# A change to a kernel

A Trainium2 kernel in raw Bass. Each change is traced through the code before it is run; then its result is given, and at the end why.

## The inputs

From the reference program:

~~~python
D_MODEL = 1024
BATCH = 1
SEQ = 256
DEPTH = 2
DEC_BATCH = 8
DEC_SEQ = 4
PAST_LEN = 1024
PAGE_SIZE = 128
N_A_LAYERS = DEPTH // 2
N_B_LAYERS = DEPTH - N_A_LAYERS
N_DENSE = (DEPTH + 1) // 2
N_MOE = DEPTH // 2
A_HEADS = 8
A_DQK = D_MODEL // (2 * A_HEADS)
A_DV = D_MODEL // A_HEADS
A_CHUNK = 64
GATE_CAP = 15.0
A_PROJ = A_HEADS * (2 * A_DQK + 2 * A_DV + 2)
B_HEADS = 8
Q_LORA = 384
KV_LORA = 256
NOPE_DIM = 128
ROPE_DIM = 64
B_DV = 128
ROPE_THETA = 10000.0
Q_BLOCK = 128
SOFTMAX_SCALE = (NOPE_DIM + ROPE_DIM) ** -0.5
D_FF = 2752
N_EXPERTS = 8
TOP_K = 2
D_FF_EXPERT = 3584
EPS = 1e-6
kernel_name = "yoco_mlstm_mla_moe_step"
~~~

The reference program's inputs, by name, type and shape:

~~~text
x_prompt: float32 [1, 256, 1024]
x_sample: float32 [8, 4, 1024]
state_C: float32 [1, 8, 8, 64, 128]
state_n: float32 [1, 8, 8, 64]
state_m: float32 [1, 8, 8]
cache_ckv: float32 [80, 128, 256]
cache_krope: float32 [80, 128, 64]
page_table: int32 [8, 8]
g_norm_a: float32 [1, 1024]
w_in_a: float32 [1, 1024, 3088]
b_gate_a: float32 [1, 16]
g_head_a: float32 [1, 8, 128]
w_out_a: float32 [1, 1024, 1024]
g_kv: float32 [1024]
w_dkv: float32 [1024, 320]
g_ckv: float32 [256]
w_uk: float32 [256, 8, 128]
w_uv: float32 [256, 8, 128]
g_norm_b: float32 [1, 1024]
w_dq: float32 [1, 1024, 384]
g_q: float32 [1, 384]
w_uq: float32 [1, 384, 1536]
w_o_b: float32 [1, 1024, 1024]
g_ffn_d: float32 [1, 1024]
w_gate_d: float32 [1, 1024, 2752]
w_up_d: float32 [1, 1024, 2752]
w_down_d: float32 [1, 2752, 1024]
g_ffn_m: float32 [1, 1024]
w_router: float32 [1, 1024, 8]
w_gate_m: float32 [1, 8, 1024, 3584]
w_up_m: float32 [1, 8, 1024, 3584]
w_down_m: float32 [1, 8, 3584, 1024]
g_final: float32 [1024]
~~~

## The kernel

This version passes the check below. Parts that the changes do not touch are left out, as marked.

~~~python
from contextlib import ExitStack
import concourse.bass as bass
from concourse import mybir
# ... lines 4 to 9 stand in the diff
TP = 256
NB, NS = 8, 4
TS = NB * NS
T = TP + TS
TOK = [(0, P, 0), (P, P, 1), (TP, TS, 2)]
# ... lines 15 to 18 left out
NOPE, ROPE = 128, 64
CKV = 256
CT = CKV // P
# ... lines 22 to 29 left out
FLAST = FF - (FT - 1) * P
E = 8
FE = 3584
CW = 512
CE = FE // CW
# ... lines 35 to 40 stand in the diff
ITEMS = E + EXTRA
GAINS = [("g_norm_a", DC), ("g_head_a", H), ("g_ffn_d", DC), ("g_kv", DC), ("g_norm_b", DC), ("g_ffn_m", DC),
         ("g_ckv", CT), ("g_q", QT)]
G0, GROWS = {}, 0
for _name, _rows in GAINS:
# ... lines 46 to 49 left out
MCONSTS = [("tri", P), ("iota", P), ("eidx", 2 * E), ("kbase", 2 * E), ("valid", 3)]
C0, CCOLS = {}, 0
for _name, _cols in CONSTS:
    C0[_name] = (CCOLS, _cols)
    CCOLS += _cols
M0, MCOLS = {}, 0
# ... lines 56 to 61 stand in the diff
    ALU = mybir.AluOpType
    ACT = mybir.ActivationFunctionType
    AX = mybir.AxisListType
    with ExitStack() as ctx:
        ctx.enter_context(nc.allow_non_contiguous_dma(reason="state vectors and gate biases: a few KiB in all"))
        def sb(name, shape, dt=F32):
# ... lines 68 to 74 stand in the diff
        gT = sb("gT", [P, GROWS])
        wg = sb("wg", [P, DC, 2 * H])
        cols = sb("cols", [P, 16])
# ... lines 78 to 84 stand in the diff
        def c(name, rows=P):
            a, n = C0[name]
# ... lines 87 to 93 stand in the diff
            n = 1
            for d in dims:
                n *= d
            v = arena[0:rows, at:at + n]
            if len(dims) == 2:
                return v.rearrange("p (a b) -> p a b", a=dims[0])
            if len(dims) == 3:
                return v.rearrange("p (a b d) -> p a b d", a=dims[0], b=dims[1])
            return v
        ident, ones = c("ident"), c("ones")
        xtok = area(0, 3, D)
# ... lines 105 to 145 left out
        ukT = area(11040, H, CKV)
        ctk = [area(13248 + 2560 * k, NPG, CKV) for k in range(2)]
        crk = [area(13248 + 2560 * k + NPG * CKV, NPG, ROPE) for k in range(2)]
        acc_sq = area(0, DC, T)
        def stdv(k):
# ... lines 151 to 159 stand in the diff
        gfin = area(11296, D)
        sl = [area(12320, CW), area(12832, CW)]
        rt = area(13344, 1600)
        lg, mk, gt, pos = (rt[:, 24 * k:24 * (k + 1)].rearrange("p (a b) -> p a b", a=3) for k in range(4))
        oh1, oh2, top = (rt[:, 96 + 24 * k:120 + 24 * k].rearrange("p (a b) -> p a b", a=3) for k in range(3))
# ... lines 165 to 170 left out
        nf = rt[:, 352:360]
        p48 = rt[:, 360:408].rearrange("p (a b) -> p a b", a=3)
        idu = sb("idu", [P, 3, 8], U32)
        names = """ld_const ld_x ld_gain ld_tiny ld_wg ld_state ld_ac ld_pages ld_wr ld_gf
            gt_full gt_ready bg_ready x_full x_ready sq_ready ss_full std_ready xn_ready
            ga_full ga_free gd_full gd_free gates_full lf_ready rows_ready uT_full uT_ready e_ready
            qe_ready inter_full inter_tok inter_ready s_full D_made exp_done W_made nd_full em_done h_made kd_made
            st_full st_free hsq_ready hss_full hstd_ready y_ready stored
            ckv_raw ckv_ready kr_ready cq_raw cq_ready ss2_full std2_ready sq2_ready
# ... lines 180 to 190 stand in the diff
            return w[:, c0:c0 + n].rearrange("(c p) n -> p c n", p=P)
        def chunk(name, w, c0, n):
            k = w.shape[0] // P
            chunks.append((name, [(k, n, 0, P, rows_of(w, c0, n))]))
# ... lines 195 to 197 left out
        for n in range(2):
            chunk(f"o{n}", w_in, 2 * hq + hv + n * CW, CW)
        for n in range(2):
            chunk(f"v{n}", w_in, 2 * hq + n * CW, CW)
        for n in range(2):
            chunk(f"out{n}", w_out, n * CW, CW)
        FCH = [(n * CW, min(CW, FF - n * CW)) for n in range((FF + CW - 1) // CW)]
# ... lines 205 to 218 left out
        chunk("uv", i["w_uv"].rearrange("c h n -> c (h n)"), 0, hv)
        for n in range(2):
            chunk(f"wo{n}", i["w_o_b"][0], n * CW, CW)
        NPRE = len(chunks)
        CH = {name: n for n, (name, _) in enumerate(chunks)}
        arrive, slot_sum = [], [0] * SLOTS
        for n, (_, parts) in enumerate(chunks):
            slot_sum[n % SLOTS] += 16 * len(parts)
            arrive.append(slot_sum[n % SLOTS])
        release = {}
# ... lines 229 to 242 stand in the diff
            n_ga, n_gd = [0], [0]
            def arrived(name):
                pe.wait_ge(w_full[CH[name] % SLOTS], arrive[CH[name]])
            def out_a():
# ... lines 247 to 255 left out
            def done_a(ins, last_of=None):
                ins.then_inc(S["ga_full"], 1)
                if last_of:
                    release[CH[last_of]] = (S["ga_full"], n_ga[0])
            def done_d(ins, last_of=None):
                ins.then_inc(S["gd_full"], 1)
                if last_of:
                    release[CH[last_of]] = (S["gd_full"], n_gd[0])
            def product(o, pairs):
                for n, (w, x) in enumerate(pairs):
                    ins = pe.matmul(o, w, x, start=(n == 0), stop=(n == len(pairs) - 1))
                return ins
            def sum_squares(k, chunks_, sq, first):
                if k:
                    pe.wait_ge(S["std_ready"], k)
                for m in range(chunks_):
                    pe.wait_ge(S["sq_ready"], first + m + 1)
# ... lines 273 to 288 left out
            w = wview("k0", DC, CW)
# ... lines 290 to 298 left out
            product(bank[4][0:H, 0:T], [(wg[:, k, 0:H], xn[:, k, :]) for k in range(DC)])
            product(bank[5][0:H, 0:T], [(wg[:, k, H:2 * H], xn[:, k, :]) for k in range(DC)]).then_inc(S["gates_full"], 1)
            arrived("q0")
            w = wview("q0", DC, CW)
            for m in range(HP):
                o = out_a()
                ins = product(o[:, 0:T], [(w[:, k, m * P:(m + 1) * P], xn[:, k, :]) for k in range(DC)])
                done_a(ins, "q0" if m == HP - 1 else None)
            for m in range(DC):
                name = f"o{m // 4}"
                arrived(name)
                w = wview(name, DC, CW)
                o = out_a()
                ins = product(o[:, 0:T], [(w[:, k, (m % 4) * P:(m % 4 + 1) * P], xn[:, k, :]) for k in range(DC)])
                done_a(ins, name if m % 4 == 3 else None)
            for n in range(2):
                name = f"v{n}"
                arrived(name)
                w = wview(name, DC, CW)
                for t0, tn, tt in TOK:
                    o = out_d()
                    ins = product(o[0:tn, :], [(xn[:, k, t0:t0 + tn], w[:, k, :]) for k in range(DC)])
# ... lines 321 to 366 left out
            def attend(h):
                if h:
                    pe.wait_ge(S["h_made"], h)
                pe.matmul(bank[4][:, 0:T], ident[0:H, h:h + 1].to_broadcast([H, P]), rA, start=True,
                          stop=True).then_inc(S["m_full"], 1)
# ... lines 372 to 492 left out
            def up_q(h):
# ... lines 494 to 500 left out
                ins = product(o[0:ROPE, 0:T], [(w[:, k, a + NOPE:a + NOPE + ROPE], cq[:, k, :]) for k in range(QT)])
# ... lines 502 to 549 left out
            def cache_transposes(b):
                pe.wait_ge(ck_full[b % 2], 16 * 2 * NPG * (b // 2 + 1))
                for g in range(6):
# ... lines 553 to 555 left out
                    part, half = g // 2, g % 2
                    for pg in range(4):
                        page = half * 4 + pg
                        src = ctk[b % 2][:, page, part * P:(part + 1) * P] if part < CT else crk[b % 2][:, page, :]
                        rows = P if part < CT else ROPE
                        ins = pe.transpose(bank[n % 2][0:rows, pg * P:(pg + 1) * P], src, ident)
# ... lines 562 to 610 left out
            arrived("uv")
            w = wview("uv", CT, hv)
            for h in range(H):
                o = out_d()
                product(o[:, TP:T].rearrange("p (b s) -> p b s", s=NS),
                        [(w[:, k, h * DV:(h + 1) * DV], qls[:, k, :, h * NS:(h + 1) * NS]) for k in range(CT)])
                ins = product(o[:, 0:TP], [(w[:, k, h * DV:(h + 1) * DV], qlat[:, k, h, :]) for k in range(CT)])
                done_d(ins, "uv" if h == H - 1 else None)
            heads_out = n_gd[0]
            for m in range(DC):
                name = f"wo{m // 4}"
                arrived(name)
                w = wview(name, DC, CW)
# ... lines 624 to 632 left out
            for t0, tn, tt in TOK:
                ins = product(bank[4][0:tn, tt * E:(tt + 1) * E], [(xn[:, k, t0:t0 + tn], wg[:, k, 0:E]) for k in range(DC)])
            ins.then_inc(S["lg_full"], 1)
            for src in (xn, xT):
                for t0, tn, tt in TOK:
                    for half in range(2):
                        o = out_d()
                        for q in range(4):
                            ins = pe.transpose(o[0:tn, q * P:(q + 1) * P], src[:, half * 4 + q, t0:t0 + tn], ident)
# ... lines 642 to 644 left out
            pe.wait_ge(S["ld_gf"], 32)
            tri = mc("tri")
            for t0, tn, tt in TOK:
                ins = product(bank[4][:, 32 + tt * E:32 + (tt + 1) * E],
                              [(ones, mk[:, s, :]) for s in range(tt)] + [(tri, mk[:, tt, :])])
            ins = product(bank[4][:, 64:64 + E], [(ones, mk[:, s, :]) for s in range(3)])
            ins.then_inc(S["rank_full"], 1)
            def gather(half):
                for q in range(4):
                    m = half * 4 + q
                    for t0, tn, tt in TOK:
                        ins = pe.matmul(bank[6 + half][:, q * P:(q + 1) * P], xtk[0:tn, tt, m * P:(m + 1) * P],
                                        Pm[0:tn, tt, :], start=(tt == 0), stop=(tt == 2))
                ins.then_inc(S["misc_full"], 1)
            pe.wait_ge(S["p_made"], 1)
            gather(0)
            gather(1)
# ... lines 662 to 683 stand in the diff
                    for q in range(KD):
# ... lines 685 to 700 stand in the diff
                free(0)
                for t0, tn, tt in TOK:
                    ins = pe.transpose(bank[6][:, t0:t0 + tn], Pg[0:tn, tt, :], ident[0:tn, 0:tn])
                ins.then_inc(S["misc_full"], 1)
                for j in range(CE - 1):
                    gate(j + 1)
                    turn(j)
                    up(j + 1)
                    down(j)
                turn(CE - 1)
                pe.wait_ge(S["p_made"], it + 2)
                free(1 + CE)
                gather(0)
                down(CE - 1)
                free(2 + CE)
                gather(1)
                pe.wait_ge(S["y_free"], it + 2)
                for u, (t0, tn, tt) in enumerate(TOK):
                    for half in range(2):
                        n = 1 + CE + 2 + 2 * u + half
                        free(n)
                        pe.matmul(bank[6 + n % 2][0:tn, :], PTg[:, t0:t0 + tn], ysb[:, half * CW:(half + 1) * CW],
                                  start=True, stop=True).then_inc(S["misc_full"], 1)
        @block.vector
        def _(v):
            chain = [0]
            def link(ins):
                chain[0] += 1
                ins.then_inc(S["dchain"], 1)
                v.wait_ge(S["dchain"], chain[0])
# ... lines 731 to 737 left out
            def normalise(k, chunks_, src, gname, dst, ready, first=True, every=True):
                if first:
                    v.wait_ge(S["std_ready"], k + 1)
                    link(v.reciprocal(stdv(k), stdv(k)))
                for m in range(chunks_):
                    ins = v.scalar_tensor_tensor(out=dst[:, m, :], in0=src[:, m, :], scalar=gain(gname, m),
                                                 in1=stdv(k), op0=ALU.mult, op1=ALU.mult)
# ... lines 745 to 749 left out
            v.tensor_scalar(tiny[:, 2:4], tiny[:, 0:2], 1.0 / CAP, None, ALU.mult).then_inc(S["bg_ready"], 1)
# ... lines 751 to 763 left out
            link(v.tensor_scalar(rU, rU, CAP, None, ALU.mult))
            link(v.tensor_scalar(rE, rE, -1.0, None, ALU.mult))
# ... lines 766 to 771 left out
            link(v.tensor_tensor(rU, rU, rA, ALU.subtract))
# ... lines 773 to 776 left out
            link(v.tensor_scalar(rE[:, 0:TP], rU[:, 0:TP], rM[:, TP - 1:TP], None, ALU.subtract))
            for t in range(NS):
                link(v.tensor_tensor(step(rE, t), step(rU, t), step(rM, NS - 1), ALU.subtract))
            zt = rZ[:, 0:TS].rearrange("p (b s) -> p b s", s=NS)
            for t in range(NS):
                link(v.tensor_tensor(zt[:, :, t], m0, step(rM, t), ALU.subtract))
            link(v.tensor_tensor(rZ[:, TS:TS + NB], m0, step(rM, NS - 1), ALU.subtract))
# ... lines 784 to 786 left out
            link(v.tensor_scalar(rA, rA, -1.0, None, ALU.mult))
            v.tensor_scalar(rM, rM, -1.0, None, ALU.mult).then_inc(S["rows_ready"], 1)
# ... lines 789 to 799 left out
            v.tensor_tensor(qdiag, qT[:, :, TP:T].rearrange("p j (b s) -> p j b s", s=NS),
                            eI[:, :, :].rearrange("p j (b s) -> p j b s", s=NS), ALU.mult).then_inc(S["qe_ready"], 1)
            for t0, tn, tt in TOK:
                o = in_d()
                free_d(v.tensor_tensor(Ke[0:tn, tt, :].rearrange("p (h k) -> p h k", h=H),
                                       o[0:tn, :].rearrange("p (h k) -> p h k", h=H),
                                       uT[0:tn, tt, H:2 * H].unsqueeze(2).to_broadcast([tn, H, DK]), ALU.mult))
# ... lines 807 to 829 left out
            for h in range(H):
# ... lines 831 to 836 left out
                v.tensor_tensor(Wt[:, 0:TP + P], Dh[h % 2][:, 0:TP + P], s[:, 0:TP + P], ALU.mult)
                v.tensor_tensor(Wt[0:TS, TP + P:WM], Dh[h % 2][0:TS, TP + P:WM], s[0:TS, TP + P:WM],
                                ALU.mult).then_inc(S["W_made"], 1)
# ... lines 840 to 843 left out
                link(v.scalar_tensor_tensor(out=den, in0=den, scalar=-1.0, in1=den, op0=ALU.mult, op1=ALU.max))
                link(v.tensor_tensor(den, den, bank[4][:, 0:T], ALU.max))
                link(v.reciprocal(den, den))
                v.tensor_tensor(xn[:, h, 0:TP], bank[5][:, 0:TP], den[:, 0:TP], ALU.mult)
                link(v.tensor_tensor(inN[:, h, :], bank[5][:, TP:T], inN[:, h, :], ALU.add))
                v.tensor_tensor(xn[:, h, TP:T], inN[:, h, :], den[:, TP:T], ALU.mult).then_inc(S["h_made"], 1)
# ... lines 850 to 855 left out
            def mask_keys(b):
                v.tensor_scalar(kmb[b % 2], Ke[0:TS, 2, :], c("bsel", TS)[:, b:b + 1], None, ALU.mult).then_inc(S["kd_made"], 1)
# ... lines 858 to 873 left out
            for h in range(H):
                v.wait_ge(S["hstd_ready"], h + 1)
                link(v.reciprocal(den, bank[4 + h % 2][:, 0:T]))
                link(v.scalar_tensor_tensor(out=xn[:, h, :], in0=xn[:, h, :], scalar=gain("g_head_a", h), in1=den,
                                            op0=ALU.mult, op1=ALU.mult))
                v.tensor_tensor(oT[:, h, :], oT[:, h, :], xn[:, h, :], ALU.mult).then_inc(S["y_ready"], 1)
# ... lines 880 to 886 left out
            for f in range(FT):
# ... lines 888 to 890 left out
                free_d(v.tensor_tensor(hT[0:rows, f, :], sg[f % 2][0:rows, :], o[0:rows, 0:T], ALU.mult))
            residual()
            normalise(2, DC, xT, "g_kv", hn, "xn_ready")
            normalise(2, DC, xT, "g_norm_b", xn, "xn_ready", first=False)
# ... lines 895 to 899 left out
            def rotate(n, src):
                v.wait_ge(S["rot_full"], n)
                v.tensor_tensor(rt2, bank[4][0:ROPE, 0:T], c("sin", ROPE), ALU.mult)
                link(v.tensor_tensor(src, src, c("cos", ROPE), ALU.mult))
# ... lines 904 to 929 left out
            def softmax_max(n, s, rows, mask_at, mask):
                mx, nb = (cols[0:rows, 4 * k + n % 2:4 * k + n % 2 + 1] for k in range(2))
# ... lines 932 to 935 left out
                v.tensor_scalar(nb, mx, -SCALE, None, ALU.mult).then_inc(S["max_ready"], 1)
            def reciprocal_sum(n, rows):
                sm = cols[0:rows, 8 + n % 2:9 + n % 2]
# ... lines 939 to 947 left out
            for u, (h, q) in enumerate(units):
                keys = (q + 1) * P
                p = prob2[u % 2][:, 0:keys]
                v.tensor_scalar(p, p, reciprocal_sum(u, P), None, ALU.mult).then_inc(S["p_ready"], 1)
# ... lines 952 to 959 left out
            def cache_evac(b):
                for g in (1, 3, 5):
                    n = 6 * b + g
                    v.wait_ge(S["tp_full"], n + 1)
                    part, half = g // 2, g % 2
                    if part < CT:
                        ins = v.tensor_copy(cacheT[:, part, half * 512:(half + 1) * 512], bank[1][:, :])
                    else:
                        ins = v.tensor_copy(cacheR[:, half * 512:(half + 1) * 512], bank[1][0:ROPE, :])
# ... lines 969 to 974 left out
            for b in range(NB):
# ... lines 976 to 988 left out
                v.tensor_scalar(osb, bank[3][0:TS, 0:CKV], rs, None, ALU.mult).then_inc(S["os_ready"], 1)
# ... lines 990 to 995 left out
            for dst in (xtk, acc):
                for t0, tn, tt in TOK:
                    for half in range(2):
                        o = in_d()
                        free_d(v.tensor_copy(dst[0:tn, tt, half * CW:(half + 1) * CW], o[0:tn, :]))
            v.wait_ge(S["lg_full"], 1)
            v.wait_ge(S["ld_gf"], 32)
            link(v.memset(rt[:, 0:408], 0.0))
            link(v.tensor_copy(lg[:, 0:2, :], bank[4][:, 0:2 * E].rearrange("p (a b) -> p a b", a=2)))
            link(v.tensor_copy(lg[0:TS, 2, :], bank[4][0:TS, 2 * E:3 * E]))
# ... lines 1006 to 1009 left out
            iota8 = mc("iota")[:, 0:E].unsqueeze(1).to_broadcast([P, 3, E])
            link(v.tensor_tensor(oh1, iota8, idf[:, :, 0:1].to_broadcast([P, 3, E]), ALU.is_equal))
            link(v.tensor_tensor(oh2, iota8, idf[:, :, 1:2].to_broadcast([P, 3, E]), ALU.is_equal))
            link(v.tensor_tensor(mk, oh1, oh2, ALU.add))
            v.tensor_tensor(mk, mk, mc("valid").unsqueeze(2).to_broadcast([P, 3, E]), ALU.mult).then_inc(S["mask_ready"], 1)
            v.tensor_tensor(gk[:, :, 1:2], top[:, :, 1:2], top[:, :, 0:1], ALU.subtract).then_inc(S["mask_ready"], 1)
            v.wait_ge(S["gk_exp"], 1)
            link(v.tensor_scalar(gk[:, :, 0:1], gk[:, :, 1:2], 1.0, None, ALU.add))
            link(v.reciprocal(gk[:, :, 0:1], gk[:, :, 0:1]))
            link(v.tensor_tensor(gk[:, :, 1:2], gk[:, :, 1:2], gk[:, :, 0:1], ALU.mult))
            link(v.tensor_tensor(oh1, oh1, gk[:, :, 0:1].to_broadcast([P, 3, E]), ALU.mult))
            link(v.tensor_tensor(oh2, oh2, gk[:, :, 1:2].to_broadcast([P, 3, E]), ALU.mult))
# ... lines 1022 to 1025 left out
            link(v.tensor_tensor(pos, pos, mk, ALU.mult))
            link(v.tensor_scalar(pos, pos, -1.0, None, ALU.add))
            link(v.tensor_copy(posI[:, :, 0:E], pos))
            link(v.tensor_copy(gateI[:, :, 0:E], gt))
            def one_hots(item):
                for tt in range(3):
                    v.tensor_scalar(Pm[:, tt, :], mc("iota"), posI[:, tt, item], None, ALU.is_equal)
                    ins = v.tensor_scalar(Pg[:, tt, :], mc("iota"), posI[:, tt, item], gateI[:, tt, item],
                                          ALU.is_equal, ALU.mult)
                return ins
            one_hots(slice(0, 1)).then_inc(S["p_made"], 1)
            two = lambda a: a.unsqueeze(2).to_broadcast([P, E, 2])
# ... lines 1038 to 1043 stand in the diff
                link(v.scalar_tensor_tensor(out=sel, in0=cum, scalar=float(j), in1=fl, op0=ALU.is_equal, op1=ALU.mult))
                link(v.tensor_tensor(s16, sel, mc("eidx"), ALU.mult))
                link(v.reduce_sum(nf[:, 1 + j:2 + j], s16, AX.X))
                link(v.tensor_tensor(s16, sel, mc("kbase"), ALU.mult))
                link(v.reduce_sum(nf[:, 6:7], s16, AX.X))
                for src, dst in ((pos, posI), (gt, gateI)):
                    link(v.tensor_tensor(p48.rearrange("p a (e k) -> p a e k", k=2),
                                         src.unsqueeze(3).to_broadcast([P, 3, E, 2]),
# ... lines 1052 to 1089 stand in the diff
                        v.wait_ge(S["misc_full"], base + n + 1)
                        a = acc[0:tn, tt, half * CW:(half + 1) * CW]
                        v.tensor_tensor(a, a, bank[6 + n % 2][0:tn, :], ALU.add).then_inc(S["misc_free"], 1)
            v.memset(cols[0:1, 14:15], 0.0).then_inc(S["acc_done"], 1)
            for t0, tn, tt in TOK:
                v.wait_ge(S["fin_ss"], tt + 1)
                s = cols[0:tn, 8 + tt:9 + tt]
                link(v.reciprocal(s, s))
                v.scalar_tensor_tensor(out=acc[0:tn, tt, :], in0=acc[0:tn, tt, :], scalar=s, in1=gfin[0:tn, :],
                                       op0=ALU.mult, op1=ALU.mult).then_inc(S["fin_ready"], 1)
        @block.scalar
        def _(a):
# ... lines 1102 to 1107 left out
            def link(ins):
                n_link[0] += 1
                ins.then_inc(S["achain"], 1)
                a.wait_ge(S["achain"], n_link[0])
# ... lines 1112 to 1115 left out
            def squares(chunks_, src, dst, sem_, first):
                for m in range(chunks_):
                    a.wait_ge(S[sem_], first + m + 1)
                    a.activation(dst[:, m, :], src[:, m, :], ACT.Square).then_inc(S["sq_ready"], 1)
# ... lines 1120 to 1124 left out
            root(0, D)
# ... lines 1126 to 1131 left out
            for m in range(HP):
                o = in_a()
                a.activation(qT[:, m, :], o[:, 0:T], ACT.Copy, scale=DK ** -0.5).then_inc(S["ga_free"], 1)
# ... lines 1135 to 1142 left out
            for h in range(H):
                a.wait_ge(S["D_made"], h + 1)
                a.activation(Dh[h % 2], Dh[h % 2], ACT.Exp).then_inc(S["exp_done"], 1)
                a.wait_ge(S["m_full"], h + 1)
# ... lines 1147 to 1160 left out
            root(1, D)
            for f in range(FT):
# ... lines 1163 to 1166 left out
                a.activation(sg[f % 2][0:rows, :], o[0:rows, 0:T], ACT.Silu).then_inc(S["ga_free"], 1)
            squares(DC, xT, xn, "gd_free", GD_CKV - DC)
            root(2, D)
# ... lines 1170 to 1175 left out
            for h in range(H):
# ... lines 1177 to 1180 left out
                a.activation(qn[h % 2], o[:, 0:T], ACT.Copy).then_inc(S["ga_free"], 1)
                o = in_a()
                a.activation(rtmp[h % 2], o[0:ROPE, 0:T], ACT.Copy).then_inc(S["ga_free"], 1)
            def col(k, n, rows=P):
                return cols[0:rows, 4 * k + n % 2:4 * k + n % 2 + 1]
# ... lines 1186 to 1191 left out
            def cache_evac(b):
                for g in (0, 2, 4):
                    a.wait_ge(S["tp_full"], 6 * b + g + 1)
                    part, half = g // 2, g % 2
                    if part < CT:
                        ins = a.activation(cacheT[:, part, half * 512:(half + 1) * 512], bank[0][:, :], ACT.Copy)
                    else:
                        ins = a.activation(cacheR[:, half * 512:(half + 1) * 512], bank[0][0:ROPE, :], ACT.Copy)
# ... lines 1200 to 1206 left out
                    cache_evac(b + 1)
            squares(DC, xT, acc_sq, "gd_free", GD_MOE - DC)
            root(5, D)
            a.wait_ge(S["mask_ready"], 2)
# ... lines 1211 to 1221 stand in the diff
                link(a.activation(xtk[0:tn, tt, :], acc[0:tn, tt, :], ACT.Square, accum_out=s))
                a.activation(s, s, ACT.Sqrt, bias=c("eps", tn), scale=1.0 / D).then_inc(S["fin_ss"], 1)
        @block.gpsimd
        def _(g):
# ... lines 1226 to 1232 left out
            g.dma_start(wg[:, :, 0:E], rows_of(i["w_router"][0], 0, E)).then_inc(S["ld_wr"], 16)
# ... lines 1234 to 1244 left out
            for n, (dst_c, dst_r) in enumerate(((out[5][0], out[6][0]), (out[10], out[11]))):
                for dst, a0, a1 in ((dst_c, 0, CKV), (dst_r, CKV, CKV + ROPE)):
                    if n == 0:
                        g.dma_start(dst.rearrange("(t p) c -> p t c", p=P), ctok[:, 0:2, a0:a1]).then_inc(S["kv_stored"], 16)
                    else:
                        g.dma_start(dst.rearrange("b s c -> (b s) c"), ctok[0:TS, 2, a0:a1]).then_inc(S["kv_stored"], 16)
# ... lines 1251 to 1257 stand in the diff
            sp.dma_start(xtok[:, 0, :], i["x_prompt"][0, 0:P, :]).then_inc(S["ld_x"], 16)
            sp.dma_start(xtok[:, 1, :], i["x_prompt"][0, P:TP, :]).then_inc(S["ld_x"], 16)
            sp.dma_start(xtok[0:TS, 2, :], i["x_sample"].rearrange("b s d -> (b s) d")).then_inc(S["ld_x"], 16)
            sp.dma_start(cs[:, :], i["const"]).then_inc(S["ld_const"], 16)
            for name, rows in GAINS:
                src = i[name][0] if len(i[name].shape) > 1 else i[name]
                if len(src.shape) == 1:
                    src = src.rearrange("(r n) -> r n", n=P)
                sp.dma_start(Dh[0][G0[name]:G0[name] + rows, 0:P], src).then_inc(S["ld_gain"], 16)
            def load_cache(b):
                with sp.Fori(0, NPG) as j:
                    page = sp.value_load(pages[0:1, bass.ds(j + b * NPG, 1)], min_val=0, max_val=i["cache_ckv"].shape[0] - 1)
                    sp.dma_start(ctk[b % 2][:, bass.ds(j, 1), :],
                                 i["cache_ckv"][bass.ds(page, 1), :, :].rearrange("g p c -> p g c")).then_inc(ck_full[b % 2], 16)
                    sp.dma_start(crk[b % 2][:, bass.ds(j, 1), :],
                                 i["cache_krope"][bass.ds(page, 1), :, :].rearrange("g p c -> p g c")).then_inc(ck_full[b % 2], 16)
            for n, (name, parts) in enumerate(chunks):
                if name == "dd4":
                    sp.wait_ge(S["stored"], 16 * STORES_A)
                    sp.wait_ge(S["ld_pages"], 16)
                    load_cache(0)
                    load_cache(1)
                if n >= SLOTS:
                    sp.wait_ge(*release[n - SLOTS])
# ... lines 1282 to 1325 stand in the diff
                sp.dma_start(dst, acc[0:tn, tt, :]).then_inc(S["outs"], 16)
            sp.wait_ge(S["outs"], 48)
            sp.wait_ge(S["stored"], 16 * STORES_A)
GA_FFN = HP + DC
# ... lines 1330 to 1335 left out
def shape_constants():
# ... lines 1337 to 1340 left out
    parts = {
        "ident": np.eye(P), "ones": np.ones((P, P)), "rot": np.zeros((P, ROPE)), "bsel": np.zeros((P, NB)),
        "eps": np.full((P, 1), EPS), "one": np.ones((P, 1)),
# ... lines 1344 to 1346 left out
    parts["smask"] = np.where((x[None, :] // NS == NB - 1) & (x[None, :] % NS <= r[:, None] % NS), 0.0, NEG)
    half = ROPE // 2
    parts["rot"][half + np.arange(half), np.arange(half)] = -1.0
    parts["rot"][np.arange(half), half + np.arange(half)] = 1.0
    parts["bsel"][t, t // NS] = 1.0
    pos = np.concatenate([np.arange(TP), PAST + t % NS]).astype(f)
    inv = (f(10000.0) ** (-np.arange(half, dtype=f) / f(half))).astype(f)
    ang = (pos[:, None] * inv[None, :]).astype(f)
    for name, fn in (("cos", np.cos), ("sin", np.sin)):
        tab = fn(ang).astype(f).T
        parts[name] = np.concatenate([tab, tab, np.zeros((P - ROPE, T))])
    const = np.concatenate([parts[n] for n, _ in CONSTS], axis=1).astype(f)
    m = {
        "tri": np.where(r[:, None] <= r[None, :], 1.0, 0.0), "iota": np.tile(r, (P, 1)),
        "eidx": np.tile(np.arange(2 * E) // 2, (P, 1)), "kbase": np.tile(P * (1 + np.arange(2 * E) % 2), (P, 1)),
        "valid": np.stack([np.ones(P), np.ones(P), r < TS], axis=1),
    }
    mconst = np.concatenate([m[n] for n, _ in MCONSTS], axis=1).astype(f)
    tri = np.where(r[:, None] <= r[None, :], 0.0, NEG)
    own = np.full((P, TS), NEG)
# ... lines 1367 to 1372 left out
    return {"const": const, "mconst": mconst, "aconst": aconst}
_INS = """x_prompt x_sample state_C state_n state_m cache_ckv cache_krope page_table g_norm_a w_in_a b_gate_a g_head_a
    w_out_a g_kv w_dkv g_ckv w_uk w_uv g_norm_b w_dq g_q w_uq w_o_b g_ffn_d w_gate_d w_up_d w_down_d g_ffn_m w_router
    w_gate_m w_up_m w_down_m g_final""".split()
_OUTS = [(1, TP, D), (NB, NS, D), (1, 1, H, DK, DV), (1, 1, H, DK), (1, 1, H), (1, TP, CKV), (1, TP, ROPE),
         (1, NB, H, DK, DV), (1, NB, H, DK), (1, NB, H), (NB, NS, CKV), (NB, NS, ROPE)]
def kernel(**inputs):
# ... lines 1380 to 1385 left out
    for name, value in named.items():
        array = np.ascontiguousarray(value)
        arrays[f"in_{name}"] = array
        handles[name] = nc.dram_tensor(f"in_{name}", array.shape, mybir.dt.from_np(array.dtype), kind="ExternalInput").ap()
    outs = [nc.dram_tensor(f"out_{n}", shape, F32, kind="ExternalOutput").ap() for n, shape in enumerate(_OUTS)]
# ... lines 1391 to 1393 left out
~~~

## The check

Each version is built for the chip and then run in the instruction-level simulator with its race detector on. The run must end, and the outputs must be finite and agree with the reference within bounds. A version can fail by a data race, a semaphore race, a deadlock, NaN or inf, wrong values, a read of memory that it has not written, or a refusal by the build. The simulator fills memory that was never written with NaN and refuses most reads of bytes that still belong to an earlier tile. The race detector takes semaphore waits and drains, with what follows from them, as order. Queue order serves between TensorE's matmuls and transposes, except in the row-tile case below; on another engine it does not order a compute instruction's write after an earlier compute instruction's read, whatever the distance. It also counts as data races, when nothing orders them, two engines on one PSUM bank and 32-partition quadrant, reads included; two matmuls from different row tiles of one tiling mode into one bank and quadrant; and two Pool instructions in which different Q7 cores both read or both write the same 16 partitions, the cores being counted from each operand's start partition. A wait on an engine's compute instruction covers its earlier compute instructions. Most reads of SBUF or PSUM bytes last written under another tensor's name are refused, padding included.

## Change 1, to the kernel above

~~~diff
--- before.py
+++ after.py
@@ -4,6 +4,7 @@
 F32 = mybir.dt.float32
 I32 = mybir.dt.int32
 U32 = mybir.dt.uint32
+F32R = mybir.dt.float32r
 P = 128
 D = 1024
 DC = D // P
@@ -35,6 +36,13 @@
 KD = CW // P
 SLOTS = 7
 SLOTW = DC * CW
+ARENA = 18368
+HALFW = SLOTW // 2
+HALVES = 7
+STAGES = 3
+ORDER = [("gate", 0), ("up", 0)] + [(kind, j + (kind != "down")) for j in range(CE - 1) for kind in ("gate", "up", "down")]
+ORDER += [("down", CE - 1)]
+IH = 2 * len(ORDER)
 EPS = 1e-6
 NEG = -1e30
 EXTRA = 4
@@ -56,6 +64,7 @@
 for _name, _cols in MCONSTS:
     M0[_name] = (MCOLS, _cols)
     MCOLS += _cols
+MAT = 13800
 WM = TP + P + TS
 ACOLS = WM + HP * P
 def build(nc, i, out):
@@ -68,7 +77,11 @@
             return ctx.enter_context(nc.sbuf_tensor(name, shape, dt))
         def sem(name):
             return ctx.enter_context(nc.semaphore(name))
-        ring = sb("ring", [P, SLOTS, SLOTW])
+        with nc.sbuf_tensor("ring", [P, SLOTS, SLOTW], F32) as ring:
+            pass
+        mring = sb("mring", [P, HALVES, HALFW])
+        sb("gap", [P, 4 * SLOTW - HALVES * HALFW])
+        wpart = sb("wpart", [P, STAGES, 2, HALFW], F32R)
         xT = sb("xT", [P, DC, T])
         xn = sb("xn", [P, DC, T])
         cs = sb("cs", [P, CCOLS])
@@ -78,7 +91,11 @@
         tiny = sb("tiny", [H, 32])
         ints = sb("ints", [1, 8], I32)
         pages = sb("pages", [1, NB * NPG], I32)
-        arena = sb("arena", [P, 18368])
+        with nc.sbuf_tensor("arena", [P, ARENA], F32) as arena:
+            pass
+        sb("below", [P, ARENA - 2 * D - 4 * CW])
+        xgp = sb("xgp", [P, 2, D], F32R)
+        hhp = sb("hhp", [P, 2, 2, CW], F32R)
         bank = [ctx.enter_context(nc.psum_tensor(f"bank{n}", [P, 512], F32)) for n in range(5)]
         wide = ctx.enter_context(nc.psum_tensor("wide", [P, 3 * 512], F32))
         bank += [wide[:, 512 * n:512 * (n + 1)] for n in range(3)]
@@ -87,7 +104,7 @@
             return cs[0:rows, a:a + n]
         def mc(name):
             a, n = M0[name]
-            return arena[:, 15000 + a:15000 + a + n]
+            return arena[:, MAT + a:MAT + a + n]
         def gain(name, k):
             return gT[:, G0[name] + k:G0[name] + k + 1]
         def area(at, *dims, rows=P):
@@ -151,9 +168,8 @@
             return den if k == 0 else area(9600 if 2 <= k <= 4 else 6912, T)
         acc = area(0, 3, D)
         xtk = area(3072, 3, D)
-        xg = area(6144, DC, P)
+        xg = [xgp[:, part, :].rearrange("p (a b) -> p a b", a=DC) for part in range(2)]
         hh = [area(7168, CW), area(7680, CW)]
-        hhT = [area(8192, CW), area(8704, CW)]
         ysb = area(9216, D)
         Pm, Pg = area(10240, 3, P), area(10624, 3, P)
         PTg = area(11008, T)
@@ -180,11 +196,12 @@
             uk_ready qn_ready rr_ready qr_ready rot_full ql_ready
             sc_full max_ready p_exp p_ready pt_full pt_ready ol_full ol_ready av_full os_ready tp_full tpa_free tpd_free
             lg_full mask_ready rank_full tables_ready p_made
-            g_full u_full d_done silu_done gu_done misc_full m_full xg_ready gk_exp acc_done fin_ss kv_stored misc_free y_full y_free
+            hi_ready lo_ready used silu_done hh_hi xg_hi gu_done misc_full m_full xg_ready gk_exp acc_done fin_ss kv_stored misc_free y_full y_free
             dchain achain fin_sq fin_ready outs""".split()
         S = {n: sem(n) for n in names}
         ck_full = [sem("ck_full0"), sem("ck_full1")]
         w_full = [sem(f"w_full{k}") for k in range(SLOTS)]
+        half_full = [sem(f"half_full{k}") for k in range(HALVES)]
         w_in, w_out = i["w_in_a"][0], i["w_out_a"][0]
         chunks = []
         def rows_of(w, c0, n):
@@ -229,14 +246,15 @@
         def wview(name, k, n):
             s = CH[name] % SLOTS
             return ring[:, s, 0:k * n].rearrange("p (c n) -> p c n", c=k)
-        def moe_slot(k):
-            n = NPRE + k
-            s = n % SLOTS
-            before = sum(1 for m in range(k) if (NPRE + m) % SLOTS == s)
-            return s, slot_sum[s] + 16 * (before + 1)
         SHARED = 1 + CE + 2 + 6
-        PER_ITEM = 3 * CE
-        SLOT_STEP = 16 * PER_ITEM // SLOTS
+        def place(h):
+            return (h + 2) % HALVES
+        def loaded(it, h):
+            return (half_full[place(h % IH)], it * (16 * IH // HALVES) + 16 * (h // HALVES + 1))
+        def stage(h):
+            return h % STAGES
+        def after(kind, j):
+            return STAGES + 2 * (ORDER.index((kind, j)) + 1)
         block = ctx.enter_context(nc.Block())
         @block.tensor
         def _(pe):
@@ -662,22 +680,30 @@
             pe.wait_ge(S["tables_ready"], 1)
             n_items = pe.value_load(ints[0:1, 0:1], min_val=E, max_val=ITEMS)
             with pe.Fori(0, n_items) as it:
-                def slot(k, a):
-                    s, v = moe_slot(k)
-                    pe.wait_ge(w_full[s], it * SLOT_STEP + v)
-                    return ring[:, s, :].rearrange("p (c n) -> p c n", c=a)
+                def parts(h, a):
+                    pe.wait_ge(S["lo_ready"], it * IH + h + 1)
+                    return [wpart[:, stage(h), part, :].rearrange("p (c n) -> p c n", c=a) for part in range(2)]
+                def split_product(o, x, w, start, stop):
+                    pe.matmul(o, x[0], w[0], start=start, stop=False)
+                    pe.matmul(o, x[1], w[0], start=False, stop=False)
+                    return pe.matmul(o, x[0], w[1], start=False, stop=stop)
                 def free(use):
                     if use == 11:
                         pe.wait_ge(S["xg_ready"], it + 2)
                     else:
                         pe.wait_ge(S["misc_free"], it * (SHARED - 1) + (max(1, use) if use <= 10 else use - 1))
+                def rows(kind, j, o):
+                    for half in range(2):
+                        w = parts(2 * ORDER.index((kind, j)) + half, DC // 2)
+                        for q in range(DC // 2):
+                            m = half * DC // 2 + q
+                            ins = split_product(o, [x[:, m, :] for x in xg], [p[:, q, :] for p in w], m == 0, m == DC - 1)
+                        ins.then_inc(S["used"], 1)
                 def gate(j):
                     pe.wait_ge(S["gu_done"], it * CE + 1 + max(0, j - 1))
-                    w = slot(3 * j, DC)
-                    product(bank[j % 2][:, :], [(xg[:, q, :], w[:, q, :]) for q in range(DC)]).then_inc(S["g_full"], 1)
+                    rows("gate", j, bank[j % 2][:, :])
                 def up(j):
-                    w = slot(3 * j + 1, DC)
-                    product(bank[2 + j % 2][:, :], [(xg[:, q, :], w[:, q, :]) for q in range(DC)]).then_inc(S["u_full"], 1)
+                    rows("up", j, bank[2 + j % 2][:, :])
                 def turn(j):
                     pe.wait_ge(S["gu_done"], it * CE + 1 + j + 1)
                     free(1 + j)
@@ -685,16 +711,19 @@
                         ins = pe.transpose(bank[6 + (1 + j) % 2][:, q * P:(q + 1) * P], hh[j % 2][:, q * P:(q + 1) * P], ident)
                     ins.then_inc(S["misc_full"], 1)
                 def down(j):
-                    w = slot(3 * j + 2, KD)
                     pe.wait_ge(S["misc_free"], it * (SHARED - 1) + j + 3)
                     if j == 0:
                         pe.wait_ge(S["y_free"], it + 1)
-                    for q in range(KD):
-                        for half in range(2):
-                            ins = pe.matmul(bank[4 + half][:, :], hhT[j % 2][:, q * P:(q + 1) * P],
-                                            w[:, q, half * CW:(half + 1) * CW],
-                                            start=(j == 0 and q == 0), stop=(j == CE - 1 and q == KD - 1))
-                    ins.then_inc(S["d_done"], 1)
+                    for half in range(2):
+                        w = parts(2 * ORDER.index(("down", j)) + half, KD // 2)
+                        for q in range(KD // 2):
+                            m = half * KD // 2 + q
+                            for n in range(2):
+                                ins = split_product(bank[4 + n][:, :],
+                                                    [hhp[:, j % 2, part, m * P:(m + 1) * P] for part in range(2)],
+                                                    [p[:, q, n * CW:(n + 1) * CW] for p in w],
+                                                    j == 0 and m == 0, j == CE - 1 and m == KD - 1)
+                        ins.then_inc(S["used"], 1)
                 pe.wait_ge(S["xg_ready"], it + 1)
                 gate(0)
                 up(0)
@@ -1038,6 +1067,7 @@
             link(v.tensor_tensor(fl.rearrange("p (e k) -> p e k", k=2), two(cnt),
                                  mc("kbase").rearrange("p (e k) -> p e k", k=2), ALU.is_gt))
             link(v.tensor_tensor_scan(cum, fl, mc("kbase"), 0.0, ALU.add, ALU.min))
+            link(v.memset(nf, 0.0))
             link(v.tensor_scalar(nf[:, 0:1], cum[:, 2 * E - 1:2 * E], float(E), None, ALU.add))
             link(v.tensor_tensor(cum, cum, fl, ALU.subtract))
             for j in range(EXTRA):
@@ -1052,38 +1082,49 @@
                                          sel.rearrange("p (e k) -> p e k", k=2).unsqueeze(1).to_broadcast([P, 3, E, 2]), ALU.mult))
                     link(v.reduce_sum(dst[:, :, E + j:E + j + 1], p48, AX.X))
                 link(v.tensor_scalar(posI[:, :, E + j], posI[:, :, E + j], nf[:, 6:7], None, ALU.subtract))
-            v.tensor_copy(ints[0:1, 0:5], nf[0:1, 0:5]).then_inc(S["tables_ready"], 1)
+            v.tensor_copy(ints[0:1, 0:2 + EXTRA], nf[0:1, 0:2 + EXTRA]).then_inc(S["tables_ready"], 1)
             v.wait_ge(S["tables_ready"], 1)
             n_items = v.value_load(ints[0:1, 0:1], min_val=E, max_val=ITEMS)
-            def take_tokens(value):
-                for half, taken in ((0, "misc_free"), (1, "xg_ready")):
-                    v.wait_ge(S["misc_full"], value + half)
-                    v.tensor_copy(xg[:, 4 * half:4 * half + 4, :].rearrange("p a b -> p (a b)"),
-                                  bank[6 + half][:, :]).then_inc(S[taken], 1)
-            v.wait_ge(S["kv_stored"], 64)
-            take_tokens(1)
+            def low(dst, src, high):
+                return v.tensor_tensor(dst, src, high.bitcast(F32), ALU.subtract)
+            def take_tokens(half, count):
+                v.wait_ge(S["xg_hi"], count)
+                cut = slice(half * CW, (half + 1) * CW)
+                low(xgp[:, 1, cut], bank[6 + half][:, :], xgp[:, 0, cut]).then_inc(S[("misc_free", "xg_ready")[half]], 1)
+            def split(it, h):
+                v.wait_ge(S["hi_ready"], it * IH + h + 1)
+                low(wpart[:, stage(h), 1, :], mring[:, place(h % IH), :], wpart[:, stage(h), 0, :]).then_inc(S["lo_ready"], 1)
+            take_tokens(0, 1)
+            take_tokens(1, 2)
             v.memset(cols[0:1, 12:13], 0.0).then_inc(S["gu_done"], 1)
+            v.memset(cols[0:1, 15:16], 0.0).then_inc(S["used"], STAGES)
             v.memset(cols[0:1, 13:14], 0.0).then_inc(S["y_free"], 1)
+            for h in range(STAGES):
+                split(0, h)
             with v.Fori(0, n_items) as it:
                 base = it * SHARED + 2
                 v.wait_ge(S["misc_full"], base + 1)
                 v.tensor_copy(PTg, bank[6][:, 0:T]).then_inc(S["misc_free"], 1)
                 one_hots(bass.ds(it + 1, 1)).then_inc(S["p_made"], 1)
-                for j in range(CE):
-                    v.wait_ge(S["silu_done"], it * CE + j + 1)
-                    v.wait_ge(S["u_full"], it * CE + j + 1)
-                    v.tensor_tensor(hh[j % 2], sl[j % 2], bank[2 + j % 2][:, :], ALU.mult).then_inc(S["gu_done"], 1)
-                    v.wait_ge(S["misc_full"], base + 1 + j + 1)
-                    if j >= 2:
-                        v.wait_ge(S["d_done"], it * CE + j - 1)
-                    v.tensor_copy(hhT[j % 2], bank[6 + (1 + j) % 2][:, :]).then_inc(S["misc_free"], 1)
-                v.wait_ge(S["misc_full"], base + 1 + CE + 1)
-                v.tensor_copy(xg[:, 0:4, :].rearrange("p a b -> p (a b)"), bank[6][:, :]).then_inc(S["misc_free"], 1)
-                v.wait_ge(S["d_done"], it * CE + CE)
-                v.tensor_copy(ysb[:, 0:CW], bank[4][:, :])
-                v.tensor_copy(ysb[:, CW:D], bank[5][:, :]).then_inc(S["y_free"], 1)
-                v.wait_ge(S["misc_full"], base + 1 + CE + 2)
-                v.tensor_copy(xg[:, 4:8, :].rearrange("p a b -> p (a b)"), bank[7][:, :]).then_inc(S["xg_ready"], 1)
+                for h in range(STAGES, IH + STAGES):
+                    split(it, h)
+                    for j in range(CE):
+                        first = 2 * ORDER.index(("up", j))
+                        if h == first + 3:
+                            v.wait_ge(S["silu_done"], it * CE + j + 1)
+                            v.wait_ge(S["used"], it * IH + after("up", j))
+                            v.tensor_tensor(hh[j % 2], sl[j % 2], bank[2 + j % 2][:, :], ALU.mult).then_inc(S["gu_done"], 1)
+                        if h == first + 5:
+                            v.wait_ge(S["hh_hi"], it * CE + j + 1)
+                            low(hhp[:, j % 2, 1, :], bank[6 + (1 + j) % 2][:, :], hhp[:, j % 2, 0, :]).then_inc(S["misc_free"], 1)
+                    if h == IH - 1:
+                        take_tokens(0, it * 2 + 3)
+                    if h == IH:
+                        v.wait_ge(S["used"], it * IH + after("down", CE - 1))
+                        v.tensor_copy(ysb[:, 0:CW], bank[4][:, :])
+                        v.tensor_copy(ysb[:, CW:D], bank[5][:, :]).then_inc(S["y_free"], 1)
+                    if h == IH + 1:
+                        take_tokens(1, it * 2 + 4)
                 for u, (t0, tn, tt) in enumerate(TOK):
                     for half in range(2):
                         n = 1 + CE + 2 + 2 * u + half
@@ -1211,11 +1252,37 @@
             a.activation(gk[:, :, 1:2], gk[:, :, 1:2], ACT.Exp).then_inc(S["gk_exp"], 1)
             a.wait_ge(S["tables_ready"], 1)
             n_items = a.value_load(ints[0:1, 0:1], min_val=E, max_val=ITEMS)
+            def take_tokens(half, full, count):
+                a.wait_ge(S["misc_full"], full)
+                a.activation(xgp[:, 0, half * CW:(half + 1) * CW], bank[6 + half][:, :], ACT.Copy).then_inc(S["xg_hi"], 1)
+            def split(it, h):
+                a.wait_ge(*loaded(it, h))
+                a.wait_ge(S["used"], it * IH + h + 1)
+                a.activation(wpart[:, stage(h), 0, :], mring[:, place(h % IH), :], ACT.Copy).then_inc(S["hi_ready"], 1)
+            a.wait_ge(S["kv_stored"], 64)
+            take_tokens(0, 1, 1)
+            take_tokens(1, 2, 2)
+            for n in (NPRE - 4, NPRE - 3, NPRE - 2):
+                a.wait_ge(*release[n])
+            for h in range(STAGES):
+                a.wait_ge(*loaded(0, h))
+                a.activation(wpart[:, stage(h), 0, :], mring[:, place(h), :], ACT.Copy).then_inc(S["hi_ready"], 1)
             with a.Fori(0, n_items) as it:
-                for j in range(CE):
-                    a.wait_ge(S["g_full"], it * CE + j + 1)
-                    a.wait_ge(S["gu_done"], it * CE + 1 + max(0, j - 1))
-                    a.activation(sl[j % 2], bank[j % 2][:, :], ACT.Silu).then_inc(S["silu_done"], 1)
+                for h in range(STAGES, IH + STAGES):
+                    split(it, h)
+                    for j in range(CE):
+                        first = 2 * ORDER.index(("gate", j))
+                        if h == first + 3:
+                            a.wait_ge(S["used"], it * IH + after("gate", j))
+                            a.wait_ge(S["gu_done"], it * CE + 1 + max(0, j - 1))
+                            a.activation(sl[j % 2], bank[j % 2][:, :], ACT.Silu).then_inc(S["silu_done"], 1)
+                        if h == 2 * ORDER.index(("up", j)) + 5:
+                            a.wait_ge(S["misc_full"], it * SHARED + 2 + 1 + j + 1)
+                            a.activation(hhp[:, j % 2, 0, :], bank[6 + (1 + j) % 2][:, :], ACT.Copy).then_inc(S["hh_hi"], 1)
+                    if h == IH - 1:
+                        take_tokens(0, it * SHARED + 2 + 1 + CE + 1, it * 2 + 3)
+                    if h == IH + 1:
+                        take_tokens(1, it * SHARED + 2 + 1 + CE + 2, it * 2 + 4)
             a.wait_ge(S["acc_done"], 1)
             for t0, tn, tt in TOK:
                 s = cols[0:tn, 8 + tt:9 + tt]
@@ -1251,7 +1318,7 @@
             NU = 2 * H
             g.wait_ge(S["ol_full"], NU + NB)
             g.dma_start(gfin, i["g_final"].rearrange("(a n) -> a n", a=1).to_broadcast([P, D])).then_inc(S["ld_gf"], 16)
-            g.dma_start(arena[:, 15000:15000 + MCOLS], i["mconst"]).then_inc(S["ld_gf"], 16)
+            g.dma_start(arena[:, MAT:MAT + MCOLS], i["mconst"]).then_inc(S["ld_gf"], 16)
             g.wait_ge(S["kv_stored"], 64)
         @block.sync
         def _(sp):
@@ -1282,44 +1349,50 @@
                 for k, w, at, rows, src in parts:
                     dst = ring[0:rows, n % SLOTS, at:at + k * w].rearrange("p (c n) -> p c n", c=k)
                     sp.dma_start(dst, src).then_inc(w_full[n % SLOTS], 16)
-            kinds = ("g_full", "u_full", "d_done")
-            def expert_chunk(e, k):
-                w = i[("w_gate_m", "w_up_m", "w_down_m")[k % 3]][0]
-                j, a = k // 3, DC if k % 3 < 2 else KD
-                if k % 3 < 2:
-                    src = w[bass.ds(e, 1), :, j * CW:(j + 1) * CW].rearrange("e (c p) n -> p (e c) n", p=P)
+            def expert_half(e, h):
+                kind, j = ORDER[h // 2]
+                w, a, half = i[f"w_{kind}_m"][0], HALFW // CW if kind != "down" else KD // 2, h % 2
+                if kind != "down":
+                    src = w[bass.ds(e, 1), half * D // 2:(half + 1) * D // 2, j * CW:(j + 1) * CW]
                 else:
-                    src = w[bass.ds(e, 1), j * CW:(j + 1) * CW, :].rearrange("e (c p) n -> p (e c) n", p=P)
-                s = moe_slot(k)[0]
-                sp.dma_start(ring[:, s, :].rearrange("p (c n) -> p c n", c=a), src).then_inc(w_full[s], 16)
+                    src = w[bass.ds(e, 1), j * CW + half * CW // 2:j * CW + (half + 1) * CW // 2, :]
+                sp.dma_start(mring[:, place(h), :].rearrange("p (c n) -> p c n", c=a),
+                             src.rearrange("e (c p) n -> p (e c) n", p=P)).then_inc(half_full[place(h)], 16)
             def item_rest(it, e):
-                for k in range(SLOTS, PER_ITEM):
-                    b = k - SLOTS
-                    sp.wait_ge(S[kinds[b % 3]], it * CE + b // 3 + 1)
-                    expert_chunk(e, k)
-            def item_first(it, e):
-                for k in range(SLOTS):
-                    b = k + PER_ITEM - SLOTS
-                    sp.wait_ge(S[kinds[b % 3]], it * CE + b // 3 + 1)
-                    expert_chunk(e, k)
-            for k in range(SLOTS):
-                if NPRE + k - SLOTS == CH["uv"]:
+                h0 = 2 * ORDER.index(("down", 0))
+                for h in range(HALVES, IH):
+                    if h != h0:
+                        sp.wait_ge(S["lo_ready"], it * IH + h - HALVES + 1)
+                        expert_half(e, h)
+                    if h == h0 + 1:
+                        expert_half(e, h0)
+            def item_first(it, e, halves=range(HALVES)):
+                for h in halves:
+                    sp.wait_ge(S["lo_ready"], it * IH + IH + h - HALVES + 1)
+                    expert_half(e, h)
+            under = [NPRE - 7, NPRE - 7, NPRE - 6, NPRE - 6, NPRE - 5, NPRE - 1, NPRE - 1]
+            for h in range(HALVES):
+                if h == 5:
                     for b in range(2, NB):
                         sp.wait_ge(S["av_full"], b - 1)
                         load_cache(b)
-                sp.wait_ge(*release[NPRE + k - SLOTS])
-                expert_chunk(0, k)
+                sp.wait_ge(*release[under[h]])
+                expert_half(0, h)
             with sp.Fori(0, E - 1) as it:
                 item_rest(it, it)
                 item_first(it, it + 1)
             item_rest(E - 1, E - 1)
+            def expert(number):
+                return sp.value_load(ints[0:1, number], min_val=0, max_val=E - 1)
             sp.wait_ge(S["tables_ready"], 1)
             n_items = sp.value_load(ints[0:1, 0:1], min_val=E, max_val=ITEMS)
+            item_first(E - 1, expert(slice(1, 2)), range(STAGES))
             with sp.If(n_items > E):
                 with sp.Fori(E, n_items) as it:
-                    e = sp.value_load(ints[0:1, bass.ds(it - (E - 1), 1)], min_val=0, max_val=E - 1)
-                    item_first(it - 1, e)
+                    e, following = expert(bass.ds(it - (E - 1), 1)), expert(bass.ds(it - (E - 2), 1))
+                    item_first(it - 1, e, range(STAGES, HALVES))
                     item_rest(it, e)
+                    item_first(it, following, range(STAGES))
             for t0, tn, tt in TOK:
                 sp.wait_ge(S["fin_ready"], tt + 1)
                 dst = out[0][0, t0:t0 + tn, :] if tt < 2 else out[1].rearrange("b s d -> (b s) d")
~~~

### Trace

**Step 1. The hunks in order.**
- Constants: F32R, HALFW=2048, HALVES=7, STAGES=3, ORDER (21 entries), IH=42.
- MAT=13800 replaces 15000 for the MoE constants.
- `ring` is closed; `mring`, `gap` and `wpart` lie over it. `arena` is closed; `below`, `xgp` and `hhp` lie over it.
- `xg` moves into `xgp`; `hhT` becomes `hhp`.
- Semaphores: g_full, u_full, d_done go; hi_ready, lo_ready, used, hh_hi, xg_hi and seven half_full come.
- `moe_slot` gives way to place, loaded, stage and after.
- Tensor queue: gate, up and down take half chunks as three products each (banks 0-5).
- Vector: nf memset, six ints, `low`, `split`, `take_tokens`, a new item loop.
- Scalar: rounds the high parts into `wpart`, `xgp`, `hhp`.
- Pool: mconst goes to MAT. Sync: half loads, `under`, a look-ahead of three halves.

**Step 2. Space and overlays.** `mring` 7·2048=14336 floats, `gap` 16384-14336=2048, `wpart` 3·2·2048=12288. The sum is 28672, exactly the old 7·4096. `below` is 18368-2048-2048=14272; with `xgp` and `hhp` it totals 18368. SBUF does not grow. MCOLS=128+128+16+16+3=291, so the constants fill 13800..14091, below `xgp`. The printed parts of `rt` end at 13344+408=13752, below MAT. Lines 165-170 are left out, but `nf` at 352 follows them.

**Step 3. Does the first `wpart` write meet a live ring chunk?** `wpart` covers ring slots 4, 5, 6. Scalar waits on `release[n]` for NPRE-4, -3, -2. That fits if NPRE % 7 is 1, and `under` assumes the same: h=0,1 give places 2,3, in slot 1, with NPRE-7. The chunk list is partly left out, so NPRE cannot be formed from the printed lines. The two lists agree with each other.

**Step 4. Load counts.** Place 3 gets h=1, then h=8: `loaded` gives 16·(1//7+1)=16, then 32. Each place gets 6 loads an item, 96 in all, equal to 16·42/7. In `item_rest`, h=8 is skipped and issued after h=9, whose wait is lo_ready 3; place 3 only needs lo_ready 2. At h=42, `loaded` asks for it·96+112 on place 2, which `item_first` supplies. The look-ahead at it=11 reads ints[5], written from the zeroed nf[5]. The counts hold.

**Step 5. Operands.** `low` reads at most one PSUM tensor, within the one-PSUM-input rule. The gate view is 4×512 and the down view 2×1024, both 2048. F32R on both matmul operands is consistent. `then_inc(S["used"], STAGES)` adds 3 on a memset; the Trainium skill's overview states that compute semaphores increment by 1, so this is a small build risk, though whether the builder enforces it is not shown. The tensor queue adds to `used` only after lo_ready, which Vector raises after that memset, so the two incrementers are ordered.

**Step 6. The first trip, queue by queue.** Vector prologue: `take_tokens(0, 1)`, `take_tokens(1, 2)`, three memsets (gu_done=1, used=3, y_free=1), then `for h in range(STAGES): split(0, h)`. That handles halves 0, 1, 2, so lo_ready becomes 3. Vector enters the item loop with base=0·16+2=2 and meets `v.wait_ge(S["misc_full"], base + 1)`, a wait for misc_full 3. Its next `split`, for h=3, stands after that wait.

Tensor: `gather(0)` and `gather(1)` of the prologue bring misc_full to 2. The item begins with `pe.wait_ge(S["xg_ready"], it + 1)`, satisfied by `take_tokens(1, 2)`. `gate(0)` waits for gu_done 1, then `parts(0)` and `parts(1)` want lo_ready 1 and 2. Both are met. `up(0)` is ORDER index 1, so halves 2 and 3. `parts(2)` wants lo_ready 3, met. `parts(3)` wants lo_ready 4.

**Step 7. Who can raise lo_ready to 4?** Only `split` on Vector increments it, and the fourth call is at h=3 inside the loop, behind misc_full 3. Who raises misc_full to 3? The transposes of `Pg` into bank 6, which the tensor queue issues after `gate(0)`, `up(0)` and `free(0)`. The hunk's context ends its line count at 700 and the unchanged text resumes with `free(0)` and the transposes, so nothing between `up(0)` and them increments misc_full. Could the queue overtake the wait? By the skill's tensor-engine page, matmuls start and complete in program order and only weight loads are pulled ahead. The transposes stay behind the blocked wait.

Scalar does not break the cycle. It raises hi_ready to 3; `split(0, 3)` waits for used 4, which the completed half 0 meets, and hi_ready can even reach 4. Vector is not there to consume it. In the old code `gate(0)` and `up(0)` depended on weight DMAs alone, so the same wait was harmless there. This cycle closes with Vector holding lo_ready at 3 and the tensor queue holding misc_full at 2.

**Step 8. Remaining places.** Later in the item the schedule is consistent. Hand trace for j=1: hh at h=9, `hhp` low part at h=11; `turn(1)` needs gate(2), halves 10 and 11, already split. The `hhp` reuse closes because `turn(j)` follows `down(j-1)` on the tensor queue. Scalar and Vector reads of banks 6 and 7 are ordered by hh_hi and xg_hi, and the next tensor write by misc_free or xg_ready. `ysb` waits for used=45, which is all 42 halves. Stage reuse: used ≥ h+1 means halves up to h-3 are done. Most of this is not reached.

**Step 9. Weighing.** The cycle at the top of item 0 needs no particular timing: STAGES=3 covers halves 0-2, while the event Vector awaits lies behind half 3. No data race is visible before it. The lesser risks are the increment by 3 and the unseen NPRE. The forecast is a hang at the first expert item, with Vector at misc_full 3 and the tensor engine at lo_ready 4.

Verdict before the run: it deadlocks (chance of passing: 3 in 100).

### Result

The version deadlocked.

~~~text
DeadlockException: Deadlock detected!
simulate(): machine quiescent with 31 timeline(s) still parked — deadlock:
  core 0 I-2756: parked on SemWait { wait: SyncWait { sync_type: semaphore, id: 181, ant_name: Some("lo_ready"), wait_mode: sem_ge_reg, wait_value: None, wait_reg: Some("PE_tmp_2753") }, receive_overhead_ns: 29 }
  core 0 I-4851: parked on SemWait { wait: SyncWait { sync_type: semaphore, id: 187, ant_name: Some("misc_full"), wait_mode: sem_ge_reg, wait_value: None, wait_reg: Some("DVE_tmp_4848") }, receive_overhead_ns: 7 }
  core 0 I-5629: parked on SemWait { wait: SyncWait { sync_type: semaphore, id: 182, ant_name: Some("used"), wait_mode: sem_ge_reg, wait_value: None, wait_reg: Some("Activation_tmp_5626") }, receive_overhead_ns: 8 }
[cut]
~~~

## Trying a fix

Steps 6 and 7 found this. I-2756 is the tensor queue at `lo_ready` 4 in `up(0)`; I-4851 is Vector at `misc_full` 3, before its `split` for h=3; I-5629 is Scalar at a `used` count that follows. The message's other timelines are cut.

~~~diff
--- before.py
+++ after.py
@@ -1104,9 +1104,10 @@
             with v.Fori(0, n_items) as it:
                 base = it * SHARED + 2
-                v.wait_ge(S["misc_full"], base + 1)
-                v.tensor_copy(PTg, bank[6][:, 0:T]).then_inc(S["misc_free"], 1)
-                one_hots(bass.ds(it + 1, 1)).then_inc(S["p_made"], 1)
                 for h in range(STAGES, IH + STAGES):
                     split(it, h)
+                    if h == STAGES:
+                        v.wait_ge(S["misc_full"], base + 1)
+                        v.tensor_copy(PTg, bank[6][:, 0:T]).then_inc(S["misc_free"], 1)
+                        one_hots(bass.ds(it + 1, 1)).then_inc(S["p_made"], 1)
                     for j in range(CE):
                         first = 2 * ORDER.index(("up", j))
~~~

`split(it, 3)` needs only half 0 finished, so `lo_ready` reaches 4, `up(0)` ends and the `Pg` transposes raise `misc_full` to 3. The `PTg` copy stays the second `misc_free` increment, ahead of the `hhp` copy at h=7, so an item still adds 15. `one_hots` still follows the transposes. The later waits close in a hand trace; what remains is a race or a value fault that the hang hid, likely small, including the overlay's unprinted NPRE. Chance of passing: 82 in 100.

The patched version passed the check.

The run confirms that the cycle is gone and that the hang hid no other fault the check can see; the patched version was not run on a chip. The patch cures the fault. Its wait at h=3 stops Vector before `split(it, 4)` until the `Pg` transposes are done, so splitting ahead for `gate(1)` gives up that overlap. By a hand trace, after `split(it, 6)` would also do, still ahead of the `hhp` copy at h=7.

## Why change 1 failed

The rule comes from the code: a wait must not stand, in its queue, before an increment that the awaited count depends on and that nothing else supplies. Before the change nothing on Vector stood between the weights and `up(0)`; the product waited for the load itself, so Vector could afford to wait first. A chip would hang too (not run): the Trainium skill's page on debugging hangs lists unsatisfiable semaphore waits as a cause.

The trace in hindsight. Steps 6 and 7 decided it. Step 7 says that in the old code `gate(0)` and `up(0)` depended on weight DMAs alone, which is too strong: `gate(0)` also waits for `gu_done`, and the item for `xg_ready`. Vector raises both counts before it reaches the wait for `misc_full`, so that wait was harmless all the same. The trace does not say where Scalar parks. Three consumed halves bring `used` to 6, so Scalar passes the waits for 4, 5 and 6, `hi_ready` reaches 6, and Scalar parks at h=6 wanting `used` 7. The register values are not printed; these are recounted from the code.

The doubt in step 5 over the increment by `STAGES` is settled for the builder and simulator, since the program ran and the patched version keeps that line. Step 3 could not form `NPRE` from the printed lines; the patched version keeps those waits and passed, so the check found no fault there.

To carry over. When operand preparation moves onto an engine that also waits for a later result of the consumer, count how many pieces are prepared ahead and compare with how many the consumer needs before it signals: here three against four.
